# A change to a kernel

A Trainium2 kernel in Tile for eight cores. Each change is traced through the code before it is run; then its result is given, and at the end why.

## The inputs

From the reference program:

~~~python
D_MODEL = 1024
BATCH = 1
SEQ = 1024
DEPTH = 1
GRID_W = 64
HG_HEADS = 4
HG_DK = 128
HG_DV = 128
HG_W = HG_HEADS * HG_DK
HG_CHUNK = 64
AT_HEADS = 8
AT_KV_HEADS = 2
AT_GROUP = AT_HEADS // AT_KV_HEADS
AT_HD = 64
AT_W = AT_HEADS * AT_HD
AT_KV_W = AT_KV_HEADS * AT_HD
Q_BLOCK = 128
ROPE_THETA = 10000.0
ROPE_AXIS_DIM = AT_HD // 2
D_FF = 2816
CONV_W = 3
EPS = 1e-6
IN_SIZES = (HG_W, HG_W, HG_W, HG_W, HG_W,
            AT_W, AT_KV_W, AT_KV_W,
            D_MODEL, D_MODEL)
D_IN = int(sum(IN_SIZES))
IN_SPLITS = tuple(int(v) for v in np.cumsum(IN_SIZES)[:-1])
kernel_name = "hybrid_hgrn2_gqa2drope_convffn_encoder"
_first_inputs = setup_float32
_narrow_inputs = setup_float32
~~~

The reference program's inputs, by name, type and shape, before any split over the cores:

~~~text
x: bfloat16 [1, 1024, 1024]
norm1_g: bfloat16 [1, 1024]
w_in: bfloat16 [1, 1024, 5376]
hg_lb_fwd: bfloat16 [2, 512]
hg_lb_bwd: bfloat16 [2, 512]
hg_onorm_g: bfloat16 [1, 128]
q_norm_g: bfloat16 [1, 64]
k_norm_g: bfloat16 [1, 64]
w_branch_a: bfloat16 [1, 512, 1024]
w_branch_b: bfloat16 [1, 512, 1024]
w_out: bfloat16 [1, 1024, 1024]
norm2_g: bfloat16 [1, 1024]
w_up: bfloat16 [1, 1024, 5632]
conv_w: bfloat16 [1, 3, 5632]
conv_b: bfloat16 [1, 5632]
w_down: bfloat16 [1, 2816, 1024]
~~~

## The kernel

This version passes the check below.

~~~python
from contextlib import ExitStack
import ml_dtypes
import numpy as np
import concourse.bass as bass
from concourse import mybir
BF = mybir.dt.bfloat16
FH = mybir.dt.float16
F32 = mybir.dt.float32
U8 = mybir.dt.uint8
AF = mybir.ActivationFunctionType
OP = mybir.AluOpType
AX = mybir.AxisListType
EPS = 1e-6
GROUPS = [list(range(8))]
def input_shard_spec():
    return {}
def _tables():
    bf = ml_dtypes.bfloat16
    eye = np.eye(128, dtype=np.float32)
    perm = np.stack([eye, eye[::-1]]).astype(bf)
    pos = np.arange(1024)
    inv = 10000.0 ** (-np.arange(0, 32, 2, dtype=np.float32) / 32.0)
    trig = []
    for d in range(2):
        t = pos if d == 0 else 1023 - pos
        cols = []
        for p in (t // 64, t % 64):
            ang = p.astype(np.float32)[:, None] * inv[None, :]
            cols.append((np.cos(ang), np.sin(ang)))
        cos = np.concatenate([cols[0][0], cols[0][0], cols[1][0], cols[1][0]], axis=1)
        sin = np.concatenate([-cols[0][1], cols[0][1], -cols[1][1], cols[1][1]], axis=1)
        cs = np.stack([cos, sin], axis=1)
        trig.append(cs.reshape(8, 128, 128).transpose(1, 0, 2).reshape(128, 1024))
    trig = np.stack(trig).astype(np.float16)
    hm = np.ones((8, 130), np.float32)
    hm[0, 0] = 0
    hm[7, 129] = 0
    core = np.concatenate([hm, (np.arange(8) % 2)[:, None].astype(np.float32)], axis=1).astype(bf)
    p = np.arange(128)
    amask = ((p[:, None] <= p[None, :]) & (p[:, None] // 64 == p[None, :] // 64)).astype(np.uint8)
    return perm, trig, core, amask
def kernel(tc, ins, outs):
    nc = tc.nc
    out = outs[0]
    pid = nc.partition_id()
    dirv = pid % 2
    head = pid // 2
    kvh = pid // 4
    perm_np, trig_np, core_np, amask_np = _tables()
    perm_d = nc.inline_tensor(perm_np, "c_perm")
    trig_d = nc.inline_tensor(trig_np, "c_trig")
    core_d = nc.inline_tensor(core_np, "c_core")
    amask_d = nc.inline_tensor(amask_np, "c_amask")
    x = ins["x"][0]
    w_in = ins["w_in"][0]
    w_up = ins["w_up"][0]
    w_down = ins["w_down"][0]
    V, S, G, T, Y = nc.vector, nc.scalar, nc.gpsimd, nc.tensor, nc.sync
    with ExitStack() as es:
        P = es.enter_context(tc.sbuf_pool(name="P", bufs=1))
        W = es.enter_context(tc.sbuf_pool(name="W", bufs=10))
        esP = ExitStack()
        PS = esP.enter_context(tc.psum_pool(name="PS", bufs=1))
        NB = {"s1": 2, "s2": 2, "pv": 1, "b1": 2, "gx": 1}
        def bank(shape, name="pb", tag="b1"):
            return PS.tile(shape, F32, name=name, tag=tag, bufs=NB[tag])
        esA = ExitStack()
        A = esA.enter_context(tc.sbuf_pool(name="A", bufs=1))
        esX = ExitStack()
        X = esX.enter_context(tc.sbuf_pool(name="X", bufs=1))
        perm = P.tile([128, 128], BF, name="perm")
        ident = P.tile([128, 128], BF, name="ident")
        S.dma_start(out=perm[:], in_=perm_d[bass.ds(dirv, 1), :, :].rearrange("a p f -> p (a f)"))
        S.dma_start(out=ident[:], in_=perm_d[0])
        nident = P.tile([128, 128], BF, name="nident")
        xt = [X.tile([128, 1024], BF, name="xt%d" % i) for i in range(8)]
        win = X.tile([128, 8, 576], BF, name="win")
        def xload(i):
            Y.dma_start(out=xt[i][:], in_=x[bass.ds((dirv * (7 - 2 * i) + i) * 128, 128), :])
        def wcols(dst0, off, n):
            Y.dma_start(out=win[:, :, dst0:dst0 + n],
                        in_=w_in[:, bass.ds(off, n)].rearrange("(k p) c -> p k c", p=128))
        for i in range(4):
            xload(i)
        wcols(256, 2560 + pid * 64, 64)
        wcols(320, 3072 + kvh * 64, 64)
        wcols(384, 512 + head * 128, 128)
        wcols(512, 3200 + kvh * 64, 64)
        for i in range(4, 8):
            xload(i)
        wcols(0, 1024 + dirv * 512 + head * 128, 128)
        xo = X.tile([128, 1024], BF, name="xo")
        xh = X.tile([2, 1024], BF, name="xh")
        Y.dma_start(out=xo[:], in_=x[bass.ds(pid * 128, 128), :])
        Y.dma_start(out=xh[0:1, :], in_=x[bass.ds((pid * 128 + 1023) % 1024, 1), :])
        Y.dma_start(out=xh[1:2, :], in_=x[bass.ds((pid * 128 + 128) % 1024, 1), :])
        wcols(128, head * 128, 128)
        vrow = P.tile([128, 3, 128], BF, name="vrow")
        V.memset(vrow[0:32, 0, :], 0.0)
        epsc = P.tile([128, 1], F32, name="epsc")
        V.memset(epsc[:], EPS)
        S.dma_start(out=vrow[0:8, 0, :], in_=ins["norm1_g"][0].rearrange("(r f) -> r f", f=128))
        S.preload_act_table_set("natural_log_exp_and_others")
        G.dma_start(out=vrow[16:18, 0, :], in_=ins["hg_lb_fwd"][:, bass.ds(head * 128, 128)])
        G.dma_start(out=vrow[18:20, 0, :], in_=ins["hg_lb_bwd"][:, bass.ds(head * 128, 128)])
        G.dma_start(out=vrow[20:21, 0, :], in_=ins["hg_onorm_g"][:, :])
        G.dma_start(out=vrow[8:16, 0, :], in_=ins["norm2_g"][0].rearrange("(r f) -> r f", f=128))
        gqk = P.tile([128, 2, 64], BF, name="gqk")
        G.dma_start(out=gqk[:, 0, :], in_=ins["q_norm_g"][0:1, :].to_broadcast([128, 64]))
        G.dma_start(out=gqk[:, 1, :], in_=ins["k_norm_g"][0:1, :].to_broadcast([128, 64]))
        trig = A.tile([128, 8, 2, 64], FH, name="trig")
        G.dma_start(out=trig[:], in_=trig_d[bass.ds(dirv, 1), :, :].rearrange("a p (t c d) -> p (a t) c d", t=8, c=2))
        corec = P.tile([128, 131], BF, name="corec")
        G.dma_start(out=corec[:], in_=core_d[bass.ds(pid, 1), :].to_broadcast([128, 131]))
        amask = P.tile([128, 128], U8, name="amask")
        G.dma_start(out=amask[:], in_=amask_d[:, :])
        G.dma_start(out=vrow[0:44, 1, :], in_=ins["conv_w"][0, 0].rearrange("(r f) -> r f", f=128))
        G.dma_start(out=vrow[44:88, 1, :], in_=ins["conv_w"][0, 1].rearrange("(r f) -> r f", f=128))
        G.dma_start(out=vrow[0:44, 2, :], in_=ins["conv_w"][0, 2].rearrange("(r f) -> r f", f=128))
        G.dma_start(out=vrow[44:88, 2, :], in_=ins["conv_b"][0].rearrange("(r f) -> r f", f=128))
        def wtile():
            return W.tile([128, 4096], BF, name="wt", tag="wt")
        gp = []
        for i in range(5):
            t = wtile()
            tv = t[:].rearrange("p (k c) -> p k c", k=8)
            c0 = (2048, 4352, 4864, 3328, 3840)[i]
            Y.dma_start(out=tv, in_=w_in[:, c0:c0 + 512].rearrange("(k p) c -> p k c", p=128))
            gp.append(tv)
        wa = wtile()[:].rearrange("p (k c) -> p k c", k=4)
        Y.dma_start(out=wa, in_=ins["w_branch_a"][0].rearrange("(k p) c -> p k c", p=128))
        wb = wtile()[:].rearrange("p (k c) -> p k c", k=4)
        Y.dma_start(out=wb, in_=ins["w_branch_b"][0].rearrange("(k p) c -> p k c", p=128))
        wo = []
        for o in range(2):
            t = wtile()[:].rearrange("p (k c) -> p k c", k=4)
            Y.dma_start(out=t, in_=ins["w_out"][0][o * 512:(o + 1) * 512, :].rearrange("(k p) c -> p k c", p=128))
            wo.append(t)
        wu, wd = [None] * 11, [None] * 6
        def load_up(i, t):
            t = t.rearrange("p (k g c) -> p k g c", k=8, g=2)
            for g in range(2):
                c0 = g * 2816 + i * 256
                Y.dma_start(out=t[:, :, g, :], in_=w_up[:, c0:c0 + 256].rearrange("(k p) c -> p k c", p=128))
            wu[i] = t
        def load_down(i, t):
            n = 4 if i < 5 else 2
            t = t.rearrange("p (k c) -> p k c", k=4)
            Y.dma_start(out=t[:, 0:n], in_=w_down[i * 512:i * 512 + n * 128, :].rearrange("(k p) c -> p k c", p=128))
            wd[i] = t
        ffn_order = []
        for i in range(6):
            ffn_order += [(load_up, 2 * i)] + ([(load_up, 2 * i + 1)] if i < 5 else []) + [(load_down, i)]
        onesm = P.tile([128, 128], BF, name="onesm")
        G.memset(onesm[:], 1.0 / 1024)
        onesh = P.tile([128, 128], BF, name="onesh")
        G.memset(onesh[:], 1.0 / 128)
        rmask = A.tile([128, 1024], BF, name="rmask")
        G.memset(rmask[:], 1.0)
        G.memset(rmask[:].rearrange("p (n c) -> p n c", c=64)[:, :, 0:1], 0.0)
        def rsqrt(dst, src, scale=1.0):
            S.activation(dst, src, AF.Ln, scale=scale, bias=epsc[:])
            S.activation(dst, dst, AF.Exp, scale=-0.5)
        uT = P.tile([128, 8, 1024], FH, name="uT", tag="uT")
        stat = A.tile([128, 16], F32, name="stat")
        permr = A.tile([128, 8, 128], FH, name="permr")
        vec = P.tile([128, 24], F32, name="vec")
        g1c, g2c, onc = vec[:, 0:8], vec[:, 8:16], vec[:, 20:21]
        corf = P.tile([128, 131], F32, name="corf")
        hmask, dflag = corf[:, 0:130], corf[:, 130:131]
        lbd = P.tile([128, 8], F32, name="lbd")
        lb, omlb, nomlb = lbd[:, 4:5], lbd[:, 5:6], lbd[:, 6:7]
        sg = A.tile([128, 1024], F32, name="sg", tag="sg")
        qh = A.tile([128, 1024], BF, name="qh")
        tok = A.tile([128, 8, 384], FH, name="tok")
        G.memset(tok[:, :, 320:384], 1.0)
        def sq_act(i):
            jk = A.tile([128, 1024], BF, name="jka", tag="ep")
            S.activation(jk[:], xt[i][:], AF.Square, accum_out=stat[:, i:i + 1])
        def sq_dve(i):
            jk = A.tile([128, 1024], BF, name="jkv", tag="en")
            V.scalar_tensor_tensor(out=jk[:], in0=xt[i][:], scalar=1.0, in1=xt[i][:],
                                   op0=OP.mult, op1=OP.mult, accum_out=stat[:, i:i + 1])
        def rs(i, n):
            rsqrt(stat[:, 8 + i:8 + i + n], stat[:, i:i + n], 1.0 / 1024)
            for ii in range(i, i + n):
                V.tensor_scalar(out=permr[:, ii, :], in0=perm[:], scalar1=stat[:, 8 + ii:9 + ii], scalar2=None, op0=OP.mult)
        def tr(hf):
            for k in range(8):
                pt = bank([128, 512], "tps", "s1" if k % 2 else "s2")
                for q in range(4):
                    T.matmul(pt[:, q * 128:(q + 1) * 128], lhsT=xt[hf * 4 + q][:, k * 128:(k + 1) * 128],
                             rhs=permr[:, hf * 4 + q, :], start=True, stop=True)
                dst = uT[:, k, hf * 512:(hf + 1) * 512]
                if k % 2 == 0:
                    S.activation(dst, pt[:], AF.Copy, scale=g1c[:, k:k + 1])
                else:
                    V.tensor_scalar(out=dst, in0=pt[:], scalar1=g1c[:, k:k + 1], scalar2=None, op0=OP.mult)
        def tokproj(i):
            pp = bank([128, 320], "pp")
            for k in range(8):
                T.matmul(pp[:], lhsT=uT[:, k, i * 128:(i + 1) * 128], rhs=win[:, k, 256:576], start=(k == 0), stop=(k == 7))
            S.activation(tok[:, i, 0:320], pp[:], AF.Copy)
        def proj(hf, w0, tag):
            pf = bank([128, 512], "pf", tag)
            for k in range(8):
                T.matmul(pf[:], lhsT=win[:, k, w0:w0 + 128], rhs=uT[:, k, hf * 512:(hf + 1) * 512],
                         start=(k == 0), stop=(k == 7))
            return pf
        def sigmoid_exp(dst, src, tmp, scale=-1.0):
            S.activation(tmp, src, AF.Exp, scale=scale)
            S.activation(tmp, tmp, AF.Ln, bias=1.0)
            S.activation(dst, tmp, AF.Exp, scale=-1.0)
        gl = A.tile([128, 1024], F32, name="gl", tag="gl")
        xT = P.tile([128, 8, 130], BF, name="xT")
        uO = P.tile([128, 8, 130], FH, name="uO")
        sqo = X.tile([128, 8, 130], BF, name="sqo")
        ro = X.tile([128, 130], FH, name="ro")
        rof = X.tile([128, 130], F32, name="rof")
        cvec = P.tile([128, 176], F32, name="cvec")
        cwc = [cvec[:, 0:44], cvec[:, 44:88], cvec[:, 88:132]]
        cbc = cvec[:, 132:176]
        def own_tr(q):
            pt = bank([128, 4, 128], "xtp", "s2" if q else "s1")
            for j in range(4):
                k = q * 4 + j
                T.matmul(pt[:, j, :], lhsT=xo[:, k * 128:(k + 1) * 128], rhs=ident[:], start=True, stop=True)
            V.tensor_copy(out=xT[:, q * 4:q * 4 + 4, 1:129], in_=pt[:])
        def own_halo():
            pt = bank([128, 8, 2], "xhp", "gx")
            for k in range(8):
                T.matmul(pt[:, k, :], lhsT=xh[0:2, k * 128:(k + 1) * 128], rhs=ident[0:2, 0:2], start=True, stop=True)
            V.tensor_copy(out=xT[:, :, 0:130:129], in_=pt[:])
        cg = A.tile([128, 8, 2, 64], FH, name="cg")
        sgn = A.tile([128, 8, 2, 64], FH, name="sgn")
        for c in range(2):
            G.tensor_tensor(out=cg[:, :, c, :], in0=trig[:, :, 0, :],
                            in1=gqk[:, c:c + 1, :].to_broadcast([128, 8, 64]), op=OP.mult)
            for ax in range(2):
                for hh in range(2):
                    d0 = ax * 32 + hh * 16
                    s0 = ax * 32 + (1 - hh) * 16
                    G.tensor_tensor(out=sgn[:, :, c, d0:d0 + 16], in0=trig[:, :, 1, d0:d0 + 16],
                                    in1=gqk[:, c:c + 1, s0:s0 + 16].to_broadcast([128, 8, 16]), op=OP.mult)
        G.tensor_scalar(out=nident[:], in0=ident[:], scalar1=-1.0, scalar2=None, op0=OP.mult)
        qT = A.tile([128, 1024], FH, name="qT")
        kT = A.tile([128, 1024], FH, name="kT")
        G.memset(qT[64:128, :], 0.0)
        G.memset(kT[64:128, :], 0.0)
        G.memset(kT[64:65, :], 1.0)
        qk_t = {}
        def qk_sum(hf):
            qk = tok[:, hf * 4:hf * 4 + 4, 0:128]
            qsq = A.tile([128, 4, 128], BF, name="qsq", tag="qsq", bufs=2)
            V.tensor_tensor(out=qsq[:], in0=qk, in1=qk, op=OP.mult)
            qms = A.tile([128, 8], F32, name="qms", tag="qms", bufs=2)
            V.tensor_reduce(out=qms[:], in_=qsq[:].rearrange("p t (c d) -> p (t c) d", d=64), axis=AX.X, op=OP.add)
            qk_t[hf] = qms
        def qk_rms(hf):
            rsqrt(qk_t[hf][:], qk_t[hf][:], 1.0 / 64)
        def qk_rope(hf):
            ts = slice(hf * 4, hf * 4 + 4)
            qk = tok[:, ts, 0:128]
            qm2 = qk_t[hf][:].rearrange("p (t c) -> p t c", c=2)
            qn = A.tile([128, 4, 128], FH, name="qn", tag="qn", bufs=2)
            V.tensor_tensor(out=qn[:].rearrange("p t (c d) -> p t c d", d=64),
                            in0=qk.rearrange("p t (c d) -> p t c d", d=64),
                            in1=qm2.unsqueeze(3).to_broadcast([128, 4, 2, 64]), op=OP.mult)
            r1 = A.tile([128, 4, 128], FH, name="r1", tag="r1", bufs=2)
            V.tensor_tensor(out=r1[:], in0=qn[:], in1=cg[:, ts].rearrange("p t c d -> p t (c d)"), op=OP.mult)
            r2 = A.tile([128, 4, 128], FH, name="r2", tag="qsq", bufs=2)
            qn5 = qn[:].rearrange("p t (x h d) -> p (t x) h d", h=2, d=16)
            r25 = r2[:].rearrange("p t (x h d) -> p (t x) h d", h=2, d=16)
            sg5 = sgn[:, ts].rearrange("p t c (x h d) -> p (t c x) h d", h=2, d=16)
            for hh in range(2):
                V.tensor_tensor(out=r25[:, :, hh, :], in0=qn5[:, :, 1 - hh, :], in1=sg5[:, :, hh, :], op=OP.mult)
            qr = A.tile([128, 4, 128], FH, name="qr", tag="qn", bufs=2)
            V.tensor_tensor(out=qr[:], in0=r1[:], in1=r2[:], op=OP.add)
            qk_t[hf] = qr
        def qk_tr(hf, c):
            pt = bank([64, 512], "qkp", "s1" if c else "s2")
            for j in range(4):
                T.matmul(pt[:, j * 128:(j + 1) * 128], lhsT=qk_t[hf][:, j, c * 64:(c + 1) * 64], rhs=ident[:],
                         start=True, stop=True)
            S.activation((kT if c else qT)[0:64, hf * 512:(hf + 1) * 512], pt[:], AF.Copy,
                         scale=1.0 if c else 0.125)
        kk = A.tile([128, 1024], BF, name="kk")
        bc = A.tile([128, 1024], F32, name="bc")
        b3 = bc[:].rearrange("p (n c) -> p n c", c=64)
        al = A.tile([128, 16], F32, name="al")
        kd = A.tile([128, 1024], BF, name="kd")
        qd = A.tile([128, 1024], BF, name="qd")
        sq_ = A.tile([128, 1024], F32, name="sq_", tag="sg")
        graw = P.tile([128, 20, 130], BF, name="graw")
        gsig = P.tile([128, 20, 130], BF, name="gsig")
        og = P.tile([128, 4, 130], BF, name="og")
        with tc.manual_schedule(engines={mybir.EngineType.Activation, mybir.EngineType.DVE, mybir.EngineType.PE}):
            sq_act(0)
            sq_dve(1)
            sq_act(2)
            vps = bank([128, 32], "vps", "gx")
            T.matmul(vps[:, 0:32], lhsT=vrow[0:32, 0, :], rhs=ident[0:32, 0:32], start=True, stop=True)
            sq_dve(3)
            V.tensor_copy(out=vec[:], in_=vps[:, 0:24])
            rs(0, 4)
            tr(0)
            sq_act(4)
            sq_dve(5)
            tokproj(0)
            tokproj(1)
            sq_act(6)
            sq_dve(7)
            rs(4, 4)
            tokproj(2)
            V.tensor_copy(out=corf[:], in_=corec[:])
            V.tensor_sub(out=lbd[:, 0:1], in0=vec[:, 16:17], in1=vec[:, 17:18])
            V.tensor_sub(out=lbd[:, 1:2], in0=vec[:, 18:19], in1=vec[:, 19:20])
            V.tensor_sub(out=lbd[:, 2:3], in0=lbd[:, 1:2], in1=lbd[:, 0:1])
            V.scalar_tensor_tensor(out=lbd[:, 4:5], in0=lbd[:, 2:3], scalar=dflag, in1=lbd[:, 0:1], op0=OP.mult, op1=OP.add)
            V.tensor_scalar(out=lbd[:, 5:6], in0=lbd[:, 4:5], scalar1=-1.0, scalar2=None, op0=OP.mult)
            sigmoid_exp(lbd[:, 4:6], lbd[:, 4:6], lbd[:, 0:2])
            f0 = proj(0, 0, "pv")
            tr(1)
            tokproj(3)
            V.tensor_scalar(out=lbd[:, 6:7], in0=lbd[:, 5:6], scalar1=-1.0, scalar2=None, op0=OP.mult)
            S.activation(gl[:, 0:512], f0[:], AF.Exp, scale=-1.0)
            f1 = proj(1, 0, "gx")
            qk_sum(0)
            qk_rms(0)
            S.activation(gl[:, 512:1024], f1[:], AF.Exp, scale=-1.0)
            qk_rope(0)
            S.activation(gl[:], gl[:], AF.Ln, bias=1.0)
            tokproj(4)
            S.activation(sg[:], gl[:], AF.Exp, scale=-1.0)
            G.tensor_scalar(out=kk[:], in0=sg[:], scalar1=nomlb, scalar2=omlb, op0=OP.mult, op1=OP.add)
            tokproj(5)
            own_tr(0)
            S.activation(gl[:], sg[:], AF.Ln, scale=omlb, bias=lb)
            own_tr(1)
            tokproj(6)
            own_halo()
            V.tensor_tensor_scan(out=bc[:], data0=rmask[:], data1=gl[:], initial=0.0, op0=OP.mult, op1=OP.add)
            G.tensor_tensor(out=sqo[:], in0=xT[:], in1=xT[:], op=OP.mult)
            G.tensor_tensor(out=uO[:], in0=xT[:], in1=g1c.unsqueeze(2).to_broadcast([128, 8, 130]), op=OP.mult)
            tokproj(7)
            qk_tr(0, 1)
            qk_tr(0, 0)
            q0 = proj(0, 128, "pv")
            qk_sum(1)
            qk_rms(1)
            bm = A.tile([128, 16, 64], F32, name="bm", tag="gl")
            V.tensor_tensor(out=bm[:], in0=b3, in1=b3[:, :, 31:32].to_broadcast([128, 16, 64]), op=OP.subtract)
            qk_rope(1)
            V.tensor_tensor(out=al[:, 0:15].unsqueeze(2), in0=bm[:, 0:15, 63:64], in1=b3[:, 1:16, 31:32], op=OP.add)
            ep = A.tile([128, 1024], BF, name="ep", tag="ep")
            en = A.tile([128, 1024], BF, name="en", tag="en")
            bmf = bm[:].rearrange("p n c -> p (n c)")
            S.activation(en[:], bmf, AF.Exp, scale=-1.0)
            q1 = proj(1, 128, "gx")
            V.tensor_tensor(out=kd[:], in0=kk[:], in1=en[:], op=OP.mult)
            ps = bank([128, 130], "rpso", "b1")
            for k in range(8):
                T.matmul(ps[:], lhsT=onesm[:], rhs=sqo[:, k, :], start=(k == 0), stop=(k == 7))
            S.activation(rof[:], ps[:], AF.Ln, bias=epsc[:])
            S.activation(ro[:], rof[:], AF.Exp, scale=-0.5)
            S.activation(sq_[:, 0:512], q0[:], AF.Exp, scale=-1.0)
            qk_tr(1, 1)
            qk_tr(1, 0)
            V.tensor_tensor(out=uO[:], in0=uO[:], in1=ro[:].unsqueeze(1).to_broadcast([128, 8, 130]), op=OP.mult)
            S.activation(sq_[:, 512:1024], q1[:], AF.Exp, scale=-1.0)
            S.activation(sq_[:], sq_[:], AF.Ln, bias=1.0)
            S.activation(sq_[:], sq_[:], AF.Exp, scale=-1.0)
            S.activation(al[:, 0:15], al[:, 0:15], AF.Exp)
        esX.close()
        PT = esA.enter_context(tc.sbuf_pool(name="PT", bufs=1))
        SIG0 = 12
        def gate_units():
            n = 0
            for i in range(5):
                for c2 in range(2):
                    pg = bank([128, 2, 130], "pg", ("s2", "s2", "gx", "pv", "gx", "gx", "b1", "gx", "b1", "gx")[n])
                    for j in range(2):
                        c = c2 * 2 + j
                        for k in range(8):
                            T.matmul(pg[:, j, :], lhsT=gp[i][:, k, c * 128:(c + 1) * 128], rhs=uO[:, k, :],
                                     start=(k == 0), stop=(k == 7))
                        if j == 0:
                            yield
                    g0 = (0, 12, 16, 4, 8)[i] + c2 * 2
                    if n < SIG0 // 2:
                        S.activation(graw[:, g0:g0 + 2, :], pg[:], AF.Copy)
                    else:
                        S.activation(gsig[:, g0:g0 + 2, :], pg[:], AF.Sigmoid)
                    n += 1
                    yield
        units = gate_units()
        def fill(n=1):
            for _ in range(n):
                next(units, None)
        nmx = PT.tile([128, 2, 8], F32, name="nmx")
        nmb = PT.tile([128, 8], FH, name="nmb")
        aT = PT.tile([64, 1026], BF, name="aT")
        G.memset(aT[:, 0:1026:1025], 0.0)
        rden = PT.tile([64, 1024], F32, name="rden")
        def smax(i, hf):
            ps = bank([128, 512], "smax", "s1")
            T.matmul(ps[:], lhsT=qT[:, i * 128:(i + 1) * 128],
                     rhs=kT[:, hf * 512:(hf + 1) * 512], start=True, stop=True)
            V.tensor_reduce(out=nmx[:, hf, i:i + 1], in_=ps[:], axis=AX.X, op=OP.max)
        def putmax(hq):
            ts = slice(hq * 4, hq * 4 + 4)
            V.tensor_tensor(out=nmb[:, ts], in0=nmx[:, 0, ts], in1=nmx[:, 1, ts], op=OP.max)
            pm = bank([128, 512], "pm", "s2")
            for j in range(4):
                i = hq * 4 + j
                T.matmul(pm[64:65, j * 128:(j + 1) * 128], lhsT=nmb[:, i:i + 1], rhs=nident[:], start=True, stop=True)
            S.activation(qT[64:65, hq * 512:(hq + 1) * 512], pm[64:65, :], AF.Copy)
        def sexp(hq, kt):
            ps = bank([128, 512], "sexp", "s2")
            T.matmul(ps[:], lhsT=kT[:, kt * 128:(kt + 1) * 128], rhs=qT[:, hq * 512:(hq + 1) * 512], start=True, stop=True)
            pe = PT.tile([128, 512], FH, name="pe", tag="pe", bufs=6)
            S.activation(pe[:], ps[:], AF.Exp)
            return pe
        def pvmm(pv, kt, pe):
            T.matmul(pv[:], lhsT=tok[:, kt, 256:384], rhs=pe[:], start=(kt == 0), stop=(kt == 7))
        def attdiv(hq, pv):
            sl = slice(hq * 512, (hq + 1) * 512)
            S.activation(rden[:, sl], pv[64:128, :], AF.Ln)
            e = S.activation(rden[:, sl], rden[:, sl], AF.Exp, scale=-1.0)
            V.tensor_tensor(out=aT[:, 1 + hq * 512:1 + (hq + 1) * 512], in0=pv[0:64, :], in1=rden[:, sl], op=OP.mult)
            return e.ins
        kdT = PT.tile([128, 8, 128], BF, name="kdT")
        asb = PT.tile([128, 8, 128], BF, name="asb")
        tn = PT.tile([128, 16, 128], BF, name="tn")
        oT = PT.tile([128, 1026], BF, name="oT")
        G.memset(asb[:], 0.0)
        G.memset(oT[:, 0:1026:1025], 0.0)
        def kdt(q):
            pt = bank([128, 4, 128], "kdp")
            for j in range(4):
                i = q * 4 + j
                T.matmul(pt[:, j, :], lhsT=kd[:, i * 128:(i + 1) * 128], rhs=ident[:], start=True, stop=True)
            S.activation(kdT[:, q * 4:q * 4 + 4, :], pt[:], AF.Copy)
        def intra(q):
            pa = bank([128, 4, 128], "pa")
            for j in range(4):
                sl = slice((q * 4 + j) * 128, (q * 4 + j + 1) * 128)
                T.matmul(pa[:, j, :], lhsT=kd[:, sl], rhs=qd[:, sl], start=True, stop=True)
            V.copy_predicated(out=asb[:, q * 4:q * 4 + 4, :], mask=amask[:].unsqueeze(1).to_broadcast([128, 4, 128]), data=pa[:])
        pu = {}
        def umm(q):
            for o in range(2):
                pu[q, o] = bank([128, 4, 128], "pu%d" % o)
            for j in range(8):
                n = q * 8 + j
                if n < 15:
                    hp = (n % 2) * 64
                    T.matmul(pu[q, n % 2][:, j // 2, :], lhsT=kdT[hp:hp + 64, n // 2, :], rhs=tok[hp:hp + 64, n // 2, 128:256],
                             start=True, stop=True)
        wsts = []
        def state(n):
            wst = PT.tile([128, 128], F32, name="wst", tag="wst", bufs=5)
            src = pu[n // 8, n % 2][:, (n % 8) // 2, :]
            if n == 0:
                V.tensor_copy(out=wst[:], in_=src)
            else:
                V.scalar_tensor_tensor(out=wst[:], in0=wsts[-1][:], scalar=al[:, n - 1:n], in1=src,
                                       op0=OP.mult, op1=OP.add)
            if n % 2:
                G.tensor_scalar(out=tn[:, n + 1, :], in0=wst[:], scalar1=al[:, n:n + 1], scalar2=None, op0=OP.mult)
            else:
                S.activation(tn[:, n + 1, :], wst[:], AF.Copy, scale=al[:, n:n + 1])
            wsts.append(wst)
        def omm(hf):
            po = bank([128, 512], "po")
            for j in range(4):
                i = hf * 4 + j
                T.matmul(po[:, j * 128:(j + 1) * 128], lhsT=tok[:, i, 128:256], rhs=asb[:, i, :],
                         start=(j == 0), stop=False, skip_group_check=True)
            for j in range(8):
                n = hf * 8 + j
                if n:
                    T.matmul(po[:, j * 64:(j + 1) * 64], lhsT=tn[:, n, :], rhs=qd[:, n * 64:(n + 1) * 64],
                             start=False, stop=(j == 7), skip_group_check=True)
            if hf:
                V.tensor_copy(out=oT[:, 1 + hf * 512:1 + (hf + 1) * 512], in_=po[:])
            else:
                S.activation(oT[:, 1 + hf * 512:1 + (hf + 1) * 512], po[:], AF.Copy)
        snd = P.tile([128, 8, 130], BF, name="snd")
        recv = P.tile([128, 8, 130], BF, name="recv")
        sndb = P.tile([64, 8, 130], BF, name="sndb")
        recvb = P.tile([64, 8, 130], BF, name="recvb")
        def put(sn, src, i, eng):
            slot = dirv * (7 - 2 * i) + i
            eng.tensor_copy(out=sn[:, bass.ds(slot, 1), :], in_=src[:, i * 128:i * 128 + 130].unsqueeze(1))
        with tc.manual_schedule(engines={mybir.EngineType.PE, mybir.EngineType.DVE}):
            kdt(0)
            kdt(1)
            S.activation(ep[:], bmf, AF.Exp)
            fill(2)
            for i in range(4):
                smax(i, 0)
                smax(i, 1)
                if i < 2:
                    V.tensor_tensor(out=qh[:, i * 512:(i + 1) * 512], in0=(q0, q1)[i][:], in1=sq_[:, i * 512:(i + 1) * 512], op=OP.mult)
                if i == 1:
                    G.tensor_tensor(out=qd[:], in0=qh[:], in1=ep[:], op=OP.mult)
                fill(1)
            putmax(0)
            smax(4, 0)
            smax(4, 1)
            fill(2)
            pv = bank([128, 512], "pv0", "pv")
            pes = []
            for kt in range(8):
                pes.append(sexp(0, kt))
                if kt < 6:
                    smax(5 + kt // 2, kt % 2)
                if kt == 5:
                    putmax(1)
                if kt:
                    pvmm(pv, kt - 1, pes[kt - 1])
                if kt == 1:
                    umm(0)
                if 2 <= kt < 6:
                    state(kt - 2)
            state(4)
            state(5)
            pvmm(pv, 7, pes[7])
            attdiv(0, pv)
            state(6)
            state(7)
            vps = bank([128, 176], "vps2", "gx")
            T.matmul(vps[:, 0:88], lhsT=vrow[0:88, 1, :], rhs=ident[0:88, 0:88], start=True, stop=True)
            T.matmul(vps[:, 88:176], lhsT=vrow[0:88, 2, :], rhs=ident[0:88, 0:88], start=True, stop=True)
            S.activation(cvec[:], vps[:], AF.Copy)
            pv = bank([128, 512], "pv1", "pv")
            pes = []
            for kt in range(8):
                pes.append(sexp(1, kt))
                if kt == 1:
                    umm(1)
                    for n in range(8, 15):
                        state(n)
                if kt:
                    pvmm(pv, kt - 1, pes[kt - 1])
                if kt == 2:
                    intra(0)
                if kt == 4:
                    intra(1)
                if kt == 6:
                    omm(0)
                if kt in (3, 5):
                    fill(2)
            pvmm(pv, 7, pes[7])
            omm(1)
            for i in range(3):
                put(sndb, aT, i, V)
            for i in range(4, 8):
                put(snd, oT, i, V)
            last_exp = attdiv(1, pv)
            for i in range(3, 8):
                put(sndb, aT, i, V)
            with tc.issue_after(last_exp), tc.manual_schedule(engines={mybir.EngineType.Activation}):
                S.activation(gsig[:, 0:4, :], graw[:, 0:4, :], AF.Sigmoid)
                S.activation(gsig[:, 12:20, :], graw[:, 12:20, :], AF.Sigmoid)
                fill(8)
                S.preload_act_table_set("natural_log_exp_and_others")
        for i in range(4):
            put(snd, oT, i, G)
        with tc.collective(replica_groups=GROUPS, shared_outs=[recv[:], recvb[:]], sems=2) as cc:
            incs = [cc.remote_dma_broadcast_einops(rc[:], sn[:], remote_sem=sem, rearrange="R p S f -> S p R f")
                    for sn, rc, sem in ((snd, recv, cc.sems[0]), (sndb, recvb, cc.sems[1]))]
            for rc, sem, inc in zip((recv, recvb), cc.sems, incs):
                cc.wait_inc(sem, inc, acquire=[rc[:]])
        esA.close()
        esP.close()
        PS = es.enter_context(tc.psum_pool(name="PB", bufs=1))
        NB = {"b1": 5, "gx": 1, "pd": 2}
        ut2 = P.tile([128, 2, 4096], BF, name="ut2", tag="uT")
        W2 = es.enter_context(tc.sbuf_pool(name="W2", bufs=5))
        gate_dma = P.tile([64, 8], BF, name="gate_dma")
        with tc.manual_schedule(engines={mybir.EngineType.SP}):
            for i, (ld, a) in enumerate(ffn_order):
                if i == 7:
                    Y.dma_start(out=gate_dma[:], in_=recvb[:, :, 0])
                if i < 2:
                    ld(a, ut2[:, i, :])
                elif 8 <= i < 13:
                    ld(a, W2.tile([128, 4096], BF, name="wt2", tag="wt2")[:])
                else:
                    ld(a, wtile()[:])
        B = es.enter_context(tc.sbuf_pool(name="B", bufs=1))
        with tc.manual_schedule(engines={mybir.EngineType.Activation, mybir.EngineType.DVE, mybir.EngineType.PE}):
            V.scalar_tensor_tensor(out=og[:], in0=graw[:, 0:4, :], scalar=onc, in1=gsig[:, 0:4, :], op0=OP.mult, op1=OP.mult)
            oh = B.tile([128, 4, 130], BF, name="oh")
            rv = recv[:].rearrange("p (h d) f -> p h d f", d=2)
            V.tensor_tensor(out=oh[:], in0=rv[:, :, 0, 0:130], in1=rv[:, :, 1, 129::-1], op=OP.add)
            sga, sgb = gsig[:, 4:12, :], gsig[:, 12:20, :]
            ohg = B.tile([128, 4, 130], BF, name="ohg")
            V.tensor_tensor(out=ohg[:], in0=oh[:], in1=og[:], op=OP.mult)
            rb = B.tile([128, 4, 130], BF, name="rb")
            rbv = recvb[:].rearrange("p (h d) f -> p h d f", d=2)
            V.tensor_copy(out=rb[0:64, :, :], in_=rbv[:, :, 0, :])
            V.tensor_copy(out=rb[64:128, :, :], in_=rbv[:, :, 1, 129::-1])
            osq = B.tile([128, 4, 130], BF, name="osq")
            S.activation(osq[:], oh[:], AF.Square)
            ors = B.tile([128, 4, 130], F32, name="ors")
            oa = B.tile([128, 4, 130], BF, name="oa")
            for q in range(2):
                ps = bank([128, 2, 130], "ops")
                T.matmul(ps[:], lhsT=onesh[:], rhs=osq[:, q * 2:q * 2 + 2, :], start=True, stop=True)
                rsqrt(ors[:, q * 2:q * 2 + 2, :], ps[:])
            mT = B.tile([128, 8, 130], BF, name="mT")
            tbs = []
            for c2 in range(4):
                pb_ = bank([128, 2, 130], "yb")
                for j in range(2):
                    c = c2 * 2 + j
                    for k in range(4):
                        T.matmul(pb_[:, j, :], lhsT=wb[:, k, c * 128:(c + 1) * 128], rhs=rb[:, k, :],
                                 start=(k == 0), stop=(k == 3))
                tb = B.tile([128, 2, 130], F32, name="tb", tag="tb", bufs=4)
                V.tensor_tensor(out=tb[:], in0=pb_[:], in1=sgb[:, c2 * 2:c2 * 2 + 2, :], op=OP.mult)
                tbs.append(tb)
            V.tensor_tensor(out=oa[:], in0=ohg[:], in1=ors[:], op=OP.mult)
            for c2 in range(4):
                pa_ = bank([128, 2, 130], "ya")
                for j in range(2):
                    c = c2 * 2 + j
                    for k in range(4):
                        T.matmul(pa_[:, j, :], lhsT=wa[:, k, c * 128:(c + 1) * 128], rhs=oa[:, k, :],
                                 start=(k == 0), stop=(k == 3))
                ta = B.tile([128, 2, 130], F32, name="ta", tag="ta", bufs=2)
                V.tensor_tensor(out=ta[:], in0=pa_[:], in1=sga[:, c2 * 2:c2 * 2 + 2, :], op=OP.mult)
                V.tensor_tensor(out=mT[:, c2 * 2:c2 * 2 + 2, :], in0=ta[:], in1=tbs[c2][:], op=OP.add)
            x2 = B.tile([128, 8, 130], F32, name="x2")
            x2b = B.tile([128, 8, 128], BF, name="x2b")
            hn = B.tile([128, 8, 130], FH, name="hn")
            sq2 = B.tile([128, 8, 130], BF, name="sq2")
            rp = bank([128, 130], "rp", "gx")
            for c2 in range(4):
                ps = bank([128, 2, 130], "wo")
                for j in range(2):
                    c = c2 * 2 + j
                    for k in range(8):
                        T.matmul(ps[:, j, :], lhsT=wo[k // 4][:, k % 4, c * 128:(c + 1) * 128], rhs=mT[:, k, :],
                                 start=(k == 0), stop=(k == 7))
                cs = slice(c2 * 2, c2 * 2 + 2)
                V.tensor_tensor(out=x2[:, cs, :], in0=ps[:], in1=xT[:, cs, :], op=OP.add)
                S.activation(sq2[:, cs, :], x2[:, cs, :], AF.Square)
                G.tensor_tensor(out=hn[:, cs, :], in0=x2[:, cs, :], in1=g2c[:, cs].unsqueeze(2).to_broadcast([128, 2, 130]), op=OP.mult)
                G.tensor_copy(out=x2b[:, cs, :], in_=x2[:, cs, 1:129])
            for k in range(8):
                T.matmul(rp[:], lhsT=onesm[:], rhs=sq2[:, k, :], start=(k == 0), stop=(k == 7))
            rf = B.tile([128, 130], F32, name="rf")
            rsqrt(rf[:], rp[:])
            rh = B.tile([128, 130], FH, name="rh")
            V.tensor_tensor(out=rh[:], in0=rf[:], in1=hmask, op=OP.mult)
            for q in range(2):
                V.tensor_tensor(out=hn[:, q * 4:q * 4 + 4, :], in0=hn[:, q * 4:q * 4 + 4, :],
                                in1=rh[:].unsqueeze(1).to_broadcast([128, 4, 130]), op=OP.mult)
            S.preload_act_table_set("silu_and_others")
        hh_ = B.tile([128, 22, 128], BF, name="hh")
        pd = [bank([128, 512], "pd%d" % hf, "pd") for hf in range(2)]
        COLS = ((0, 512), (512, 256), (768, 256))
        def down(j, piece):
            c0, n = COLS[piece]
            T.matmul(pd[c0 // 512][:, c0 % 512:c0 % 512 + n], lhsT=hh_[:, j, :], rhs=wd[j // 4][:, j % 4, c0:c0 + n],
                     start=False, stop=(j == 21), skip_group_check=True)
        cv, ups = {}, {}
        def up(j):
            ps = bank([128, 2, 130], "up")
            for g in (1, 0):
                for k in range(8):
                    T.matmul(ps[:, g, :], lhsT=wu[j // 2][:, k, g, (j % 2) * 128:(j % 2) * 128 + 128], rhs=hn[:, k, :],
                             start=(k == 0), stop=(k == 7))
            ups[j] = ps
        def conv(j):
            ps = ups.pop(j)
            a, b = {}, {}
            for g in (1, 0):
                ct = g * 22 + j
                a[g] = B.tile([128, 128], F32, name="c0", tag="c0", bufs=4)
                S.activation(a[g][:], ps[:, g, 0:128], AF.Identity, scale=cwc[0][:, ct:ct + 1], bias=cbc[:, ct:ct + 1])
            for t in (1, 2):
                for g in (1, 0):
                    ct = g * 22 + j
                    b[g] = B.tile([128, 128], F32, name="c%d" % t, tag="c%d" % t, bufs=4)
                    V.scalar_tensor_tensor(out=b[g][:], in0=ps[:, g, t:t + 128], scalar=cwc[t][:, ct:ct + 1], in1=a[g][:],
                                           op0=OP.mult, op1=OP.add)
                    a[g] = b[g]
            cv[j] = a
        def gate(j):
            c = cv.pop(j)
            sl_ = B.tile([128, 128], F32, name="sl_", tag="sl_", bufs=3)
            S.activation(sl_[:], c[1][:], AF.Silu)
            G.tensor_tensor(out=hh_[:, j, :], in0=c[0][:], in1=sl_[:], op=OP.mult)
        osb = B.tile([128, 1024], BF, name="osb")
        everyt = P.tile([128, 8192], BF, name="every", tag="uT")
        outv = out[0].rearrange("(r p) f -> p r f", p=128)
        with tc.manual_schedule(engines={mybir.EngineType.PE, mybir.EngineType.DVE, mybir.EngineType.Activation}):
            for j in range(22):
                up(j)
                conv(j)
                if j == 1:
                    for hf in range(2):
                        for c in range(4):
                            T.matmul(pd[hf][:, c * 128:(c + 1) * 128], lhsT=x2b[:, hf * 4 + c, :], rhs=ident[:],
                                     start=(c == 0), stop=False, skip_group_check=True)
                if j >= 1:
                    gate(j - 1)
                if j >= 3:
                    down(j - 3, 0)
            gate(21)
            down(19, 0)
            for j in range(12):
                down(j, 1)
            for j in (20, 21):
                down(j, 0)
            S.activation(osb[:, 0:512], pd[0][:], AF.Copy)
            for j in range(12, 22):
                down(j, 1)
            V.tensor_copy(out=osb[:, 512:768], in_=pd[1][:, 0:256])
            for j in range(22):
                down(j, 2)
            S.activation(osb[:, 768:1024], pd[1][:, 256:512], AF.Copy)
        ehs = [everyt[:, c0 * 8:(c0 + n) * 8].rearrange("p (r f) -> p r f", r=8) for c0, n in COLS]
        with tc.collective(replica_groups=GROUPS, shared_outs=ehs, sems=3) as cc:
            incs = [cc.remote_dma_broadcast_einops(eh, osb[:, c0:c0 + n], remote_sem=sem, repeat="R p f -> S p R f")
                    for (c0, n), eh, sem in zip(COLS, ehs, cc.sems)]
            for eh, sem, inc in zip(ehs, cc.sems, incs):
                cc.wait_inc(sem, inc, acquire=[eh])
        for (c0, n), eh in zip(COLS, ehs):
            Y.dma_start(out=outv[:, :, c0:c0 + n], in_=eh)
~~~

## The check

Each version is built for the chip and then run in the instruction-level simulator with its race detector on. The run must end, and the outputs must be finite and agree with the reference within bounds. A version can fail by a data race, a semaphore race, a deadlock, NaN or inf, wrong values, a read of memory that it has not written, or a refusal by the build. The simulator fills memory that was never written with NaN and refuses most reads of bytes that still belong to an earlier tile. Tile gives a tile its slot at its first write; tiles of one tag take their slots in the order in which the code first writes them, while other ready work may be reordered; a deadlock over slots is found when the kernel is built. The race detector takes semaphore waits and drains, with what follows from them, as order. Queue order serves between TensorE's matmuls and transposes, except in the row-tile case below; on another engine it does not order a compute instruction's write after an earlier compute instruction's read, whatever the distance. It also counts as data races, when nothing orders them, two engines on one PSUM bank and 32-partition quadrant, reads included; two matmuls from different row tiles of one tiling mode into one bank and quadrant; and two Pool instructions in which different Q7 cores both read or both write the same 16 partitions, the cores being counted from each operand's start partition. A wait on an engine's compute instruction covers its earlier compute instructions. Most reads of SBUF or PSUM bytes last written under another tensor's name are refused, padding included.

## Change 1, to the kernel above

~~~diff
--- before.py
+++ after.py
@@ -278,7 +278,7 @@
             V.tensor_tensor(out=qr[:], in0=r1[:], in1=r2[:], op=OP.add)
             qk_t[hf] = qr
         def qk_tr(hf, c):
-            pt = bank([64, 512], "qkp", "s1" if c else "s2")
+            pt = bank([64, 512], "qkp", "s2" if hf or not c else "s1")
             for j in range(4):
                 T.matmul(pt[:, j * 128:(j + 1) * 128], lhsT=qk_t[hf][:, j, c * 64:(c + 1) * 64], rhs=ident[:],
                          start=True, stop=True)
@@ -294,6 +294,13 @@
         graw = P.tile([128, 20, 130], BF, name="graw")
         gsig = P.tile([128, 20, 130], BF, name="gsig")
         og = P.tile([128, 4, 130], BF, name="og")
+        nmx = A.tile([128, 2, 8], F32, name="nmx")
+        kd2 = A.tile([128, 1024], BF, name="kd2")
+        def smax(i, hf):
+            ps = bank([128, 512], "smax", "s1")
+            T.matmul(ps[:], lhsT=qT[:, i * 128:(i + 1) * 128],
+                     rhs=kT[:, hf * 512:(hf + 1) * 512], start=True, stop=True)
+            V.tensor_reduce(out=nmx[:, hf, i:i + 1], in_=ps[:], axis=AX.X, op=OP.max)
         with tc.manual_schedule(engines={mybir.EngineType.Activation, mybir.EngineType.DVE, mybir.EngineType.PE}):
             sq_act(0)
             sq_dve(1)
@@ -339,6 +346,10 @@
             own_tr(1)
             tokproj(6)
             own_halo()
+            vps = bank([128, 176], "vps2", "gx")
+            T.matmul(vps[:, 0:88], lhsT=vrow[0:88, 1, :], rhs=ident[0:88, 0:88], start=True, stop=True)
+            T.matmul(vps[:, 88:176], lhsT=vrow[0:88, 2, :], rhs=ident[0:88, 0:88], start=True, stop=True)
+            S.activation(cvec[:], vps[:], AF.Copy)
             V.tensor_tensor_scan(out=bc[:], data0=rmask[:], data1=gl[:], initial=0.0, op0=OP.mult, op1=OP.add)
             G.tensor_tensor(out=sqo[:], in0=xT[:], in1=xT[:], op=OP.mult)
             G.tensor_tensor(out=uO[:], in0=xT[:], in1=g1c.unsqueeze(2).to_broadcast([128, 8, 130]), op=OP.mult)
@@ -346,6 +357,8 @@
             qk_tr(0, 1)
             qk_tr(0, 0)
             q0 = proj(0, 128, "pv")
+            smax(0, 0)
+            smax(1, 0)
             qk_sum(1)
             qk_rms(1)
             bm = A.tile([128, 16, 64], F32, name="bm", tag="gl")
@@ -358,27 +371,31 @@
             S.activation(en[:], bmf, AF.Exp, scale=-1.0)
             q1 = proj(1, 128, "gx")
             V.tensor_tensor(out=kd[:], in0=kk[:], in1=en[:], op=OP.mult)
+            S.activation(al[:, 0:15], al[:, 0:15], AF.Exp)
+            G.tensor_tensor(out=kd2[:, 0:960].rearrange("p (n c) -> p n c", c=64), in0=kd[:, 0:960].rearrange("p (n c) -> p n c", c=64),
+                            in1=al[:, 0:15].unsqueeze(2).to_broadcast([128, 15, 64]), op=OP.mult)
             ps = bank([128, 130], "rpso", "b1")
             for k in range(8):
                 T.matmul(ps[:], lhsT=onesm[:], rhs=sqo[:, k, :], start=(k == 0), stop=(k == 7))
             S.activation(rof[:], ps[:], AF.Ln, bias=epsc[:])
             S.activation(ro[:], rof[:], AF.Exp, scale=-0.5)
-            S.activation(sq_[:, 0:512], q0[:], AF.Exp, scale=-1.0)
+            smax(2, 0)
+            smax(3, 0)
             qk_tr(1, 1)
             qk_tr(1, 0)
             V.tensor_tensor(out=uO[:], in0=uO[:], in1=ro[:].unsqueeze(1).to_broadcast([128, 8, 130]), op=OP.mult)
+            S.activation(sq_[:, 0:512], q0[:], AF.Exp, scale=-1.0)
             S.activation(sq_[:, 512:1024], q1[:], AF.Exp, scale=-1.0)
             S.activation(sq_[:], sq_[:], AF.Ln, bias=1.0)
             S.activation(sq_[:], sq_[:], AF.Exp, scale=-1.0)
-            S.activation(al[:, 0:15], al[:, 0:15], AF.Exp)
         esX.close()
         PT = esA.enter_context(tc.sbuf_pool(name="PT", bufs=1))
-        SIG0 = 12
+        SIG0 = 10
         def gate_units():
             n = 0
             for i in range(5):
                 for c2 in range(2):
-                    pg = bank([128, 2, 130], "pg", ("s2", "s2", "gx", "pv", "gx", "gx", "b1", "gx", "b1", "gx")[n])
+                    pg = bank([128, 2, 130], "pg", ("s2", "s2", "pv", "gx", "gx", "s2", "s2", "b1", "s2", "b1")[n])
                     for j in range(2):
                         c = c2 * 2 + j
                         for k in range(8):
@@ -397,19 +414,14 @@
         def fill(n=1):
             for _ in range(n):
                 next(units, None)
-        nmx = PT.tile([128, 2, 8], F32, name="nmx")
         nmb = PT.tile([128, 8], FH, name="nmb")
         aT = PT.tile([64, 1026], BF, name="aT")
         G.memset(aT[:, 0:1026:1025], 0.0)
         rden = PT.tile([64, 1024], F32, name="rden")
-        def smax(i, hf):
-            ps = bank([128, 512], "smax", "s1")
-            T.matmul(ps[:], lhsT=qT[:, i * 128:(i + 1) * 128],
-                     rhs=kT[:, hf * 512:(hf + 1) * 512], start=True, stop=True)
-            V.tensor_reduce(out=nmx[:, hf, i:i + 1], in_=ps[:], axis=AX.X, op=OP.max)
-        def putmax(hq):
+        def maxrow(hq):
             ts = slice(hq * 4, hq * 4 + 4)
             V.tensor_tensor(out=nmb[:, ts], in0=nmx[:, 0, ts], in1=nmx[:, 1, ts], op=OP.max)
+        def putmax(hq):
             pm = bank([128, 512], "pm", "s2")
             for j in range(4):
                 i = hq * 4 + j
@@ -437,42 +449,41 @@
         G.memset(oT[:, 0:1026:1025], 0.0)
         def kdt(q):
             pt = bank([128, 4, 128], "kdp")
-            for j in range(4):
+            n = 3 if q else 4
+            for j in range(n):
                 i = q * 4 + j
-                T.matmul(pt[:, j, :], lhsT=kd[:, i * 128:(i + 1) * 128], rhs=ident[:], start=True, stop=True)
-            S.activation(kdT[:, q * 4:q * 4 + 4, :], pt[:], AF.Copy)
+                T.matmul(pt[:, j, :], lhsT=kd2[:, i * 128:(i + 1) * 128], rhs=ident[:], start=True, stop=True)
+            if q:
+                T.matmul(pt[0:64, 3, :], lhsT=kd2[:, 896:960], rhs=ident[:], start=True, stop=True)
+                S.activation(kdT[0:64, 7, :], pt[0:64, 3, :], AF.Copy)
+            S.activation(kdT[:, q * 4:q * 4 + n, :], pt[:, 0:n, :], AF.Copy)
         def intra(q):
-            pa = bank([128, 4, 128], "pa")
+            pa = bank([128, 4, 128], "pa", "b1" if q else "pv")
+            pas.append(pa)
             for j in range(4):
                 sl = slice((q * 4 + j) * 128, (q * 4 + j + 1) * 128)
                 T.matmul(pa[:, j, :], lhsT=kd[:, sl], rhs=qd[:, sl], start=True, stop=True)
-            V.copy_predicated(out=asb[:, q * 4:q * 4 + 4, :], mask=amask[:].unsqueeze(1).to_broadcast([128, 4, 128]), data=pa[:])
-        pu = {}
+        def amsk(q):
+            V.copy_predicated(out=asb[:, q * 4:q * 4 + 4, :], mask=amask[:].unsqueeze(1).to_broadcast([128, 4, 128]), data=pas[q][:])
+        pu, pas = {}, []
         def umm(q):
             for o in range(2):
-                pu[q, o] = bank([128, 4, 128], "pu%d" % o)
+                pu[q, o] = bank([128, 4, 128], "pu%d" % o, "s1" if q else "b1")
             for j in range(8):
                 n = q * 8 + j
                 if n < 15:
                     hp = (n % 2) * 64
                     T.matmul(pu[q, n % 2][:, j // 2, :], lhsT=kdT[hp:hp + 64, n // 2, :], rhs=tok[hp:hp + 64, n // 2, 128:256],
                              start=True, stop=True)
-        wsts = []
         def state(n):
-            wst = PT.tile([128, 128], F32, name="wst", tag="wst", bufs=5)
             src = pu[n // 8, n % 2][:, (n % 8) // 2, :]
             if n == 0:
-                V.tensor_copy(out=wst[:], in_=src)
+                V.tensor_copy(out=tn[:, 1, :], in_=src)
             else:
-                V.scalar_tensor_tensor(out=wst[:], in0=wsts[-1][:], scalar=al[:, n - 1:n], in1=src,
+                V.scalar_tensor_tensor(out=tn[:, n + 1, :], in0=tn[:, n, :], scalar=al[:, n:n + 1], in1=src,
                                        op0=OP.mult, op1=OP.add)
-            if n % 2:
-                G.tensor_scalar(out=tn[:, n + 1, :], in0=wst[:], scalar1=al[:, n:n + 1], scalar2=None, op0=OP.mult)
-            else:
-                S.activation(tn[:, n + 1, :], wst[:], AF.Copy, scale=al[:, n:n + 1])
-            wsts.append(wst)
         def omm(hf):
-            po = bank([128, 512], "po")
+            po = bank([128, 512], "po", "s1" if hf else "b1")
             for j in range(4):
                 i = hf * 4 + j
                 T.matmul(po[:, j * 128:(j + 1) * 128], lhsT=tok[:, i, 128:256], rhs=asb[:, i, :],
@@ -494,66 +505,68 @@
             slot = dirv * (7 - 2 * i) + i
             eng.tensor_copy(out=sn[:, bass.ds(slot, 1), :], in_=src[:, i * 128:i * 128 + 130].unsqueeze(1))
         with tc.manual_schedule(engines={mybir.EngineType.PE, mybir.EngineType.DVE}):
+            def qmul(i):
+                V.tensor_tensor(out=qh[:, i * 512:(i + 1) * 512], in0=(q0, q1)[i][:], in1=sq_[:, i * 512:(i + 1) * 512], op=OP.mult)
+            S.activation(ep[:], bmf, AF.Exp)
+            smax(0, 1)
+            smax(1, 1)
+            fill(1)
+            smax(2, 1)
+            fill(1)
+            smax(3, 1)
+            maxrow(0)
             kdt(0)
+            fill(1)
+            smax(4, 0)
+            putmax(0)
+            smax(4, 1)
+            qmul(0)
+            fill(1)
             kdt(1)
-            S.activation(ep[:], bmf, AF.Exp)
-            fill(2)
-            for i in range(4):
-                smax(i, 0)
-                smax(i, 1)
-                if i < 2:
-                    V.tensor_tensor(out=qh[:, i * 512:(i + 1) * 512], in0=(q0, q1)[i][:], in1=sq_[:, i * 512:(i + 1) * 512], op=OP.mult)
-                if i == 1:
-                    G.tensor_tensor(out=qd[:], in0=qh[:], in1=ep[:], op=OP.mult)
-                fill(1)
-            putmax(0)
-            smax(4, 0)
-            smax(4, 1)
-            fill(2)
             pv = bank([128, 512], "pv0", "pv")
             pes = []
             for kt in range(8):
                 pes.append(sexp(0, kt))
                 if kt < 6:
                     smax(5 + kt // 2, kt % 2)
-                if kt == 5:
-                    putmax(1)
+                if kt == 2:
+                    qmul(1)
+                    G.tensor_tensor(out=qd[:], in0=qh[:], in1=ep[:], op=OP.mult)
                 if kt:
                     pvmm(pv, kt - 1, pes[kt - 1])
-                if kt == 1:
+                if kt == 6:
                     umm(0)
-                if 2 <= kt < 6:
-                    state(kt - 2)
-            state(4)
-            state(5)
+                    maxrow(1)
+                    putmax(1)
+                    state(0)
+                    state(1)
+            umm(1)
             pvmm(pv, 7, pes[7])
+            state(2)
+            state(3)
+            fill(1)
             attdiv(0, pv)
-            state(6)
-            state(7)
-            vps = bank([128, 176], "vps2", "gx")
-            T.matmul(vps[:, 0:88], lhsT=vrow[0:88, 1, :], rhs=ident[0:88, 0:88], start=True, stop=True)
-            T.matmul(vps[:, 88:176], lhsT=vrow[0:88, 2, :], rhs=ident[0:88, 0:88], start=True, stop=True)
-            S.activation(cvec[:], vps[:], AF.Copy)
-            pv = bank([128, 512], "pv1", "pv")
+            for n in range(4, 8):
+                state(n)
+            pv = bank([128, 512], "pv1", "gx")
             pes = []
             for kt in range(8):
                 pes.append(sexp(1, kt))
-                if kt == 1:
-                    umm(1)
-                    for n in range(8, 15):
-                        state(n)
                 if kt:
                     pvmm(pv, kt - 1, pes[kt - 1])
                 if kt == 2:
                     intra(0)
-                if kt == 4:
                     intra(1)
-                if kt == 6:
+                    amsk(0)
+                    for n in range(8, 11):
+                        state(n)
+                    amsk(1)
+                    for n in range(11, 15):
+                        state(n)
+                if kt == 5:
                     omm(0)
-                if kt in (3, 5):
-                    fill(2)
+            omm(1)
             pvmm(pv, 7, pes[7])
-            omm(1)
             for i in range(3):
                 put(sndb, aT, i, V)
             for i in range(4, 8):
@@ -564,7 +577,7 @@
             with tc.issue_after(last_exp), tc.manual_schedule(engines={mybir.EngineType.Activation}):
                 S.activation(gsig[:, 0:4, :], graw[:, 0:4, :], AF.Sigmoid)
                 S.activation(gsig[:, 12:20, :], graw[:, 12:20, :], AF.Sigmoid)
-                fill(8)
+                fill(20)
                 S.preload_act_table_set("natural_log_exp_and_others")
         for i in range(4):
             put(snd, oT, i, G)
~~~

### Trace

1. The hunks in diff order.
   - `qk_tr`: half 1 now always takes tag `s2`.
   - `nmx`, `kd2` and `smax` move to, or are new in, pool `A`; `smax` uses `s1`.
   - `vps2`/`cvec` moves into the first block, tag `gx`.
   - `smax(0..3, 0)` are issued early, on `s1`.
   - `al`'s Exp moves up, and a Pool multiply writes `kd2[:, 0:960]`.
   - `sq_`'s first Exp moves down.
   - `SIG0` goes 12 to 10, and the tag list of `gate_units` changes.
   - `putmax` is split into `maxrow` and `putmax`.
   - `kdt` reads `kd2`, and its second call stops at column 960.
   - `intra`/`amsk` are split, with tags `pv` and `b1`; `umm` uses `b1` then `s1`; `omm` uses `b1` then `s1`.
   - `state` writes `tn` directly.
   - The main loop is reordered: `pv1` goes to `gx`, and the `fill` calls are moved or dropped.
   - The last `fill(8)` becomes `fill(20)`.

2. `kd2` coverage. The Pool multiply writes columns 0 to 959. `kdt(0)` reads 0 to 511; `kdt(1)` reads blocks 4, 5, 6 (512 to 895) and then 896 to 959. Column 960 upward is not read. `kdT[64:128, 7, :]` is unwritten, and `umm` stops at n=14, whose `hp` is 0, so it reads `kdT[0:64, 7, :]` only. Every byte has a writer, and the operands are SBUF bf16 and F32, legal on Pool.

3. Is the recurrence still the same? Before: W_n = al[n-1]·W_{n-1} + U_n and tn[n+1] = al[n]·W_n. Multiplying by al[n] gives tn[n+1] = al[n]·tn[n] + al[n]·U_n. The last factor is now inside `kd2`, chunk n scaled by `al[n]`. n=0 copies al[0]·U_0, and n=14 uses `al[:, 14:15]`. The algebra agrees; the state is now rounded to bf16.

4. Do early `smax` calls see row 64 of `qT` as zero? `G.memset(qT[64:128, :], 0.0)` comes first. `putmax(0)` writes row 64 for columns 0 to 511 after `smax(0..3, 0..1)`. `putmax(1)` at kt=6 comes after `smax(7, 1)` at kt=5. The half-0 keys come from `qk_tr(0, 1)`, issued earlier. The values hold.

5. First-block banks. `own_halo`, `vps2` and `q1` share `gx`; the cvec copy sits on ACT before anything that needs `q1`. On `s1` the run after `tr(1)` is `own_tr(0)`, `qk_tr(0,1)`, `smax(0,0)`, `smax(1,0)`, `smax(2,0)`, `smax(3,0)`, with reductions and copies in each engine's order. `vrow[0:88, 1:3]` is fully loaded by the four DMAs. Nothing circular appears.

6. The gate generator by hand. One `next` runs `pg = bank(...)`, eight matmuls for j=0, and stops at `if j == 0: yield`. The following `next` runs j=1, the evacuating `S.activation`, and yields. Each unit therefore takes two fills, and its bank stays held between them. The fills in the new main block are: after `smax(1, 1)`, after `smax(2, 1)`, after `kdt(0)`, after `qmul(0)`. These four finish units 0 and 1, both `s2`. The fifth is after `state(3)`. The next call is `fill(20)` near the end, since `if kt in (3, 5): fill(2)` is removed.

7. The fifth fill starts unit 2. Its tag is index 2 of `("s2", "s2", "pv", "gx", ...)`, so `pv`, with `NB["pv"]` = 1. Question: can it get the bank while `pv0` is in it? `pv0`'s readers are the Ln and the DVE multiply of `attdiv(0, pv)`, which follow on ACT and DVE and need only `pvmm(pv, 7, ...)`, issued before. PE can stall until that multiply is done, and `state(2)` and `state(3)` need only `umm(0)`. This first stall resolves by itself. Unit 2 then holds the single `pv` slot with only j=0 written.

8. Who wants `pv` next? `pv1` moved to `gx`, so not that. At kt=2 of the second loop `intra(0)` runs `bank([128, 4, 128], "pa", "b1" if q else "pv")` with q=0: tag `pv`. Its first matmul needs the slot of unit 2. Unit 2 frees it only after `S.activation(graw[:, g0:g0 + 2, :], pg[:], AF.Copy)`, which is emitted by the first `next` of `fill(20)`.

9. Can that copy run before `intra(0)`? Two links say no.
   - PE is under `tc.manual_schedule(engines={PE, DVE})`, and unit 2's j=1 matmuls are written after `omm(1)`, hence after `intra(0)`.
   - If the nested block, which names only Activation, were to free PE's order, the copy itself is still inside `tc.issue_after(last_exp)`. `last_exp` is the Exp of `attdiv(1, pv)`, which reads `pv1`; that needs `pvmm` for kt=7, and on PE it follows `intra(0)`.

   Either way the ring closes: `intra(0)` waits for the `pv` slot, the slot for unit 2's copy, the copy for `last_exp`, and `last_exp` for PE work queued behind `intra(0)`. It does not depend on timing, and slot cycles are found at build.

10. Gate values, independently. `gsig[:, 12:20, :]` is computed from `graw[:, 12:20, :]` before `fill(20)`. Units 0 and 1 wrote only `graw[:, 0:4]`. Units 2, 3 and 4 write `graw` 12 to 17 later in the code, and unit 5 (n=5, not below `SIG0 // 2` = 5) writes `gsig` 18 and 19 directly. So the sigmoid reads unwritten `graw`. This is a second fault, reachable only if the kernel builds and runs.

11. Other `s1`/`b1` traffic, briefly. `umm(1)` takes both `s1` banks after the `smax` tiles are reduced; `omm(1)` takes `s1` after the even or odd states have read. `intra(1)` and `omm(0)` use `b1` after `umm(0)`'s reads by `state(0)` to `state(7)`. No further cycle shows. The Trainium skill's page on PSUM gives 8 banks per partition, and the tags still sum to 2+2+1+2+1 = 8.

12. Weighing. The unwritten read of step 10 is certain once running, but the slot cycle of steps 7 to 9 stands ahead of it on every schedule and is met while the kernel is built. The forecast is a deadlock over the single `pv` bank, held by the half-finished gate unit 2 when `intra(0)` asks for it.

Verdict before the run: it deadlocks (chance of passing: 3 in 100).

### Result

The version deadlocked.

~~~text
concourse.bass_interp.DeadlockException: Deadlock detected!
Tile pa_843 (needed by I-844, InstMatmult from kernel.py::465) is waiting for a slot of tag 'pv' of pool 'PS' (bufs=1); all of that tag's slots are held by pg_812.
Tile wt_1105 (needed by I-1106, InstDMACopy from kernel.py::144) is waiting for a slot of tag 'wt' (without tag= or offset=, a tile's tag is its name) of pool 'W' (bufs=10); all of that tag's slots are held by wt_1100, wt_1102, wt_174, wt_176, wt_178, wt_180, wt_182, wt_184, wt_186, wt_188.
If the tiles on a line above must be live at the same time, raise bufs= for their tag or give some of them another tag.
Core 0, ins I-845, InstMatmult from kernel.py::465 deadlocked waiting for instruction I-844, InstMatmult from kernel.py::465 to start in instruction I-845
Core 0, ins I-846, InstMatmult from kernel.py::465 deadlocked waiting for instruction I-844, InstMatmult from kernel.py::465 to start in instruction I-846
Core 0, ins I-851, InstMatmult from kernel.py::465 deadlocked waiting for instruction I-850, InstMatmult from kernels/tile_own_f
~~~

## Trying a fix

Steps 6 to 9 found it: `pg_812` is gate unit 2, left half-done by the fifth fill; `pa_843`, needed by I-844, is `intra(0)`. `fill(6)` completes units 2 to 4. Step 10's fault is mended too: the wide sigmoid stops at 18, since unit 5 writes `gsig` 18 and 19 directly.

~~~diff
--- before.py
+++ after.py
@@ -545,5 +545,5 @@
             state(2)
             state(3)
-            fill(1)
+            fill(6)
             attdiv(0, pv)
             for n in range(4, 8):
@@ -577,5 +577,5 @@
             with tc.issue_after(last_exp), tc.manual_schedule(engines={mybir.EngineType.Activation}):
                 S.activation(gsig[:, 0:4, :], graw[:, 0:4, :], AF.Sigmoid)
-                S.activation(gsig[:, 12:20, :], graw[:, 12:20, :], AF.Sigmoid)
+                S.activation(gsig[:, 12:18, :], graw[:, 12:18, :], AF.Sigmoid)
                 fill(20)
                 S.preload_act_table_set("natural_log_exp_and_others")
~~~

Unit 2's copy no longer waits for `last_exp`, so `intra(0)` gets `pv`. Units 3 and 4 use `gx` after `qmul(1)` has freed `q1`, and their copies free it for `pv1`. Ten calls remain, and `fill(20)` drains them. All of `graw[:, 12:18]` is written before its sigmoid. No tile is added. The main remaining risks are the bf16 state and an unseen order in the large rewrite. Chance of passing: 83 in 100.

The patched version passed the check.

The run confirms that the slot cycle is gone and that the values agree; the patched version was not run on a chip. The patch cures the fault. Neither hunk was tested alone, so the narrower sigmoid rests on the code. Given up: unit 2 is no longer split across other PE work, and `pv1` now waits on `gx` for units 3 and 4. Unit 2's first matmul still waits for `pv0`.

## Why change 1 failed

The rule that decides the case, slots given at first write in code order, comes from the check's text. It follows that a tile that holds the only slot of its tag has to be finished by work that does not stand behind the tag's next user.

Before the change, every gate unit was finished before another tile needed its bank, and `intra` used `b1`.

The second fault has its own rule: the sigmoid may read only `graw` columns whose copy stands before it in the code, and a column sent straight to `gsig` has no `graw` value at all. With `SIG0 // 2` at 6, units 0 to 5 wrote all of `graw[:, 12:20]` ahead of the sigmoid.

The `wt_1105` line is likely a consequence: the stalled units still hold `gp` tiles.

The trace in hindsight. The forecast of a deadlock was right. Steps 6 to 9 decided it, and the message names the pair that they predicted. The failing run left step 10 untested, because that version never ran. The code supports step 10. The patched version lacks that fault: `fill(6)` finishes units 2 to 4 ahead of the sigmoid, which reads only `12:18`. Its pass agrees with step 10 but does not show the fault by itself.

To carry over. When the stepping of a generator that holds a PSUM slot across a yield changes, or its tags do, count the calls and ask at each pause which tag's slot stays held, whether that tag has a slot left for its next user and, if not, whether that user is written before the call that frees it. Unit 1 pauses across `putmax(0)`, also on `s2`, without harm, because `s2` has two slots.
